# A change to a kernel

A Trainium2 kernel in Tile for eight cores. Each change is traced through the code before it is run; then its result is given, and at the end why.

## The inputs

From the reference program:

~~~python
D_MODEL = 2048
BATCH = 1
SEQ = 512
DEPTH = 1
GRID_W = 64
CTX_LEN = 256
N_HEADS = 16
QK_NOPE = 128
QK_ROPE = 64
V_DIM = 128
Q_LORA = 512
KV_LORA = 512
ROPE_THETA = 10000.0
N_FOURIER_GROUPS = 4
FOURIER_GROUP_DIM = 256
FOURIER_DIM = N_FOURIER_GROUPS * FOURIER_GROUP_DIM
KV_END = KV_LORA + QK_ROPE
IN_SPLITS = (KV_LORA, KV_END, KV_END + Q_LORA, KV_END + Q_LORA + FOURIER_DIM,
             KV_END + Q_LORA + FOURIER_DIM + D_MODEL)
IN_DIM = KV_END + Q_LORA + FOURIER_DIM + 2 * D_MODEL
PEER_HEADS = 8
N_KEYS = 128
N_EXPERTS = N_KEYS * N_KEYS
PEER_KEY_DIM = 256
PEER_HALF = PEER_KEY_DIM // 2
PEER_TOPK = 16
Q_BLOCK = 128
TOKEN_BLOCK = 128
DEEPNORM_ALPHA = (2.0 * DEPTH) ** 0.25
DEEPNORM_BETA = (8.0 * DEPTH) ** -0.25
EPS = 1e-6
kernel_name = 'hybrid_mla_fnet_peer_dit_block'
_drawn_inputs = setup_float32
def setup_float32(seed: int = 0) -> dict:
    key = jax.random.key(0)
    ks = jax.random.split(key, 24)
    L, D = DEPTH, D_MODEL
    def nrm(k, shape, s):
        return jax.random.normal(k, shape, jnp.float32) * s
    return {
        'x': nrm(ks[0], (BATCH, SEQ, D), 1.0),
        'c': nrm(ks[1], (BATCH, D), 1.0),
        'ctx': nrm(ks[2], (BATCH, CTX_LEN, D), 1.0),
        'c_ctx': nrm(ks[3], (D,), 1.0),
        'w_mod': nrm(ks[4], (L, D, 6 * D), 0.5 * D ** -0.5),
        'b_mod': nrm(ks[5], (L, 6 * D), 0.01),
        'w_in': nrm(ks[6], (L, D, IN_DIM), D ** -0.5),
        'b_in': nrm(ks[7], (L, IN_DIM), 0.01),
        'q_norm_g': 1.0 + nrm(ks[8], (L, Q_LORA), 0.01),
        'w_uq': nrm(ks[9], (L, Q_LORA, N_HEADS * (QK_NOPE + QK_ROPE)), Q_LORA ** -0.5),
        'kv_norm_g': 1.0 + nrm(ks[10], (L, KV_LORA), 0.01),
        'w_ukv': nrm(ks[11], (L, KV_LORA, N_HEADS * (QK_NOPE + V_DIM)), KV_LORA ** -0.5),
        'w_o_mla': nrm(ks[12], (L, N_HEADS * V_DIM, D), (N_HEADS * V_DIM) ** -0.5),
        'w_fourier': nrm(ks[13], (L, FOURIER_DIM, D), FOURIER_DIM ** -0.5),
        'w_out': nrm(ks[14], (L, D, D), DEEPNORM_BETA * D ** -0.5),
        'ln1_g': 1.0 + nrm(ks[15], (L, D), 0.01),
        'ln1_b': nrm(ks[16], (L, D), 0.01),
        'peer_wq': nrm(ks[17], (L, D, PEER_HEADS * PEER_KEY_DIM), D ** -0.5),
        'peer_keys': nrm(ks[18], (L, PEER_HEADS, 2, N_KEYS, PEER_HALF), PEER_HALF ** -0.5),
        'peer_u': nrm(ks[19], (L, N_EXPERTS, D), D ** -0.5),
        'peer_v': nrm(ks[20], (L, N_EXPERTS, D), DEEPNORM_BETA * PEER_HEADS ** -0.5),
        'ln2_g': 1.0 + nrm(ks[21], (L, D), 0.01),
        'ln2_b': nrm(ks[22], (L, D), 0.01),
    }
def setup_float32(seed=0):
    import zlib
    import numpy as np
    out = dict(_drawn_inputs(seed))
    spreads = {}
    factors = {'ctx': 8.0,
     'c_ctx': 6.689,
     'b_mod': 8.0,
     'b_in': 8.0,
     'q_norm_g': 8.0,
     'w_uq': 8.0,
     'kv_norm_g': 8.0,
     'ln1_g': 29.01,
     'ln1_b': 30.325,
     'ln2_g': 30.124,
     'ln2_b': 31.216,
     'peer_wq': 8.0,
     'peer_keys': 8.0,
     'peer_u': 8.0,
     'peer_v': 8.0}
    for name, (base, spread) in spreads.items():
        noise = np.random.default_rng([zlib.crc32(name.encode()), seed]).standard_normal(out[name].shape)
        drawn = base * np.exp(spread * noise) if base else spread * noise
        out[name] = __import__('jax').numpy.asarray(drawn.astype(out[name].dtype))
    for name, factor in factors.items():
        out[name] = (out[name] * factor).astype(out[name].dtype)
    return out
def setup_inputs():
    return {k: jnp.asarray(v).astype(jnp.bfloat16) for k, v in setup_float32(0).items()}
~~~

## The kernel

This version passes the check below. Parts that the changes do not touch are left out, as marked.

~~~python
import math
import numpy as np
import concourse.bass as bass
import concourse.tile as tile
from concourse import mybir
F32 = mybir.dt.float32
F16 = mybir.dt.float16
BF = mybir.dt.bfloat16
I32 = mybir.dt.int32
U32 = mybir.dt.uint32
AF = mybir.ActivationFunctionType
ALU = mybir.AluOpType
AX = mybir.AxisListType
RG = [list(range(8))]
ALL = ("core_a", "core_b", "hbm")
EPS = 1e-6
ALPHA = 2.0 ** 0.25
KB = 1024
def input_shard_spec():
    return {
        "w_uq": (None, None, ALL),
        "w_ukv": (None, None, ALL),
        "w_o_mla": (None, None, ALL),
        "w_fourier": (None, None, ALL),
        "peer_wq": (None, None, ALL),
        "peer_keys": (None, ALL, None, None, None),
        "peer_u": (None, ALL, None),
        "peer_v": (None, ALL, None),
    }
def _tables():
# ... lines 31 to 35 left out
    sel = np.zeros((64, 5, 128), np.float16)
    sel4 = np.zeros((64, 4), np.float32)
    row = np.arange(64)
    rk = (row % 16) // 2
# ... lines 40 to 47 left out
    t["iota"] = np.broadcast_to(np.arange(128, dtype=np.float16), (128, 128)).copy()
    row = np.repeat(np.arange(8, dtype=np.float32), 64)
    col = np.tile(np.arange(64, dtype=np.float32), 8)
    inv = (10000.0 ** (-np.arange(0, 32, 2, dtype=np.float32) / 32)).astype(np.float32)
    ang = np.concatenate([row[:, None] * inv, col[:, None] * inv], -1)
    cos, sin = np.cos(ang), np.sin(ang)
    idx = (p % 64) // 2
    t["ropeq"] = np.stack([cos.T[idx], sin.T[idx]], 1).astype(np.float32)
    kr = np.zeros((8, 128, 2, 96), np.float32)
    kr[:, :, 0, 64:] = 1.0
    for r in range(8):
        tok = (np.arange(4)[:, None] * 128 + r * 16 + np.arange(16)[None, :]).reshape(-1)
        kr[r, :, 0, 0:64] = cos[tok].T[idx]
        kr[r, :, 1, 0:64] = sin[tok].T[idx]
    t["ropek"] = kr
    rot = np.zeros((64, 2, 128), np.float32)
    for q in range(128):
        m = q % 64
        rot[m, 0, q] = 1.0
        rot[m ^ 1, 1, q] = -1.0 if m % 2 == 0 else 1.0
    t["rotc"] = rot
    n = np.arange(512)
    ph = 2 * np.pi * (np.outer(n, n) % 512) / 512
    c, s = np.cos(ph) / math.sqrt(512), np.sin(ph) / math.sqrt(512)
    cs = np.zeros((2, 128, 4, 512), np.float16)
    for h in range(2):
        sl = slice(h * 256, h * 256 + 256)
        full = np.concatenate([c[:, sl], -s[:, sl]], 1)
        cs[h] = full.reshape(4, 128, 512).transpose(1, 0, 2)
    t["dfts"] = cs
    n = np.arange(256)
    ph = 2 * np.pi * (np.outer(n, n) % 256) / 256
    cc = np.concatenate([np.cos(ph) / 16, np.sin(ph) / 16], 1)
    t["dftc"] = cc.reshape(2, 128, 512).transpose(1, 0, 2).astype(np.float16).copy()
    return t
LIFE = {
    "wKV": (18432, 0, 1.1), "wQ": (16384, 0, 1.3), "ropek": (768, 0, 1.2), "rotc": (1024, 0, 1.2), "wmod1": (16384, 0, 0), "xo": (4096, 0, 0), "xn": (8192, 0, 0.3), "hx32": (6144, 0.4, 0.5),
    "hxp": (6144, 0.4, 1.3), "hxs": (2048, 0.4, 1.2), "bC1": (2176, 0, 1.3), "lok": (1536, 1.1, 1.2), "krl": (384, 1.1, 1.2), "krs": (384, 1.1, 1.2),
    "krt": (768, 1.15, 1.2), "xsk": (1536, 1.1, 1.2), "sqk": (1536, 1.1, 1.2), "xgk": (1536, 1.1, 1.2), "loq": (1024, 1.3, 2), "xsq": (1024, 1.3, 2),
    "sqq": (1024, 1.3, 2), "xgq": (1024, 1.3, 2), "hxA": (16384, 0.6, 4.94),
    "wG": (24576, 0, 4.94),
    "ltsk": (1728, 1.15, 2.2), "ltsq": (1024, 1.3, 2.2), "latk": (13824, 1.15, 3.9), "latq": (8192, 1.3, 3),
    "dftc": (2048, 0, 2.5), "dfts": (4096, 0, 2.5), "fsb": (2048, 2, 2.5), "acs": (4096, 2, 2.5), "ysb": (1024, 2.4, 2.9),
    "yall": (8192, 2.4, 5.3), "gates": (4096, 4, 5.5), "wuq": (3072, 0, 3), "wukv": (4096, 0, 3.1), "ropeq": (4096, 0, 3),
    "ropew": (2048, 0.3, 3), "qT": (2048, 3, 4.9), "kT": (3072, 3, 4.9), "qr": (1024, 3, 4.9), "qa": (2048, 3, 5.5),
    "qb": (2048, 3, 5.5), "vsb": (4096, 3, 4.9), "pT0": (8192, 4, 4.9), "pT1": (8192, 4, 4.9), "pe0": (1536, 4, 4.9),
    "pe1": (1536, 4, 4.9), "pe2": (1536, 4, 4.9), "osb0": (1024, 4, 5), "osb1": (1024, 4.8, 5), "oall0": (8192, 4.5, 5.4),
    "oall1": (8192, 4.9, 5.4), "wo": (8192, 2, 5.4), "wf": (4096, 2, 5.3), "wmod2": (32768, 1.4, 4.55), "bmod2": (2048, 1.4, 4.55),
    "m2s": (4096, 4, 4.9), "csl2": (1024, 0, 4.9), "m2all": (4096, 4, 5.3), "m2hl": (4096, 4.55, 5.3), "sel": (1280, 2, 5.3), "g1b": (4096, 4, 8.2), "g2c": (1024, 4, 12),
    "wout0": (16384, 4.6, 7), "wout1": (16384, 4.6, 7), "wout2": (16384, 4.95, 7), "wout3": (16384, 4.95, 7), "xr": (2048, 2, 8.2),
    "us0": (4096, 4.6, 8.9), "us1": (4096, 4.6, 8.9), "us2": (4096, 4.6, 8.9), "us3": (4096, 4.6, 8.9), "us4": (4096, 4.95, 8.9), "us5": (4096, 4.95, 8.9), "us6": (4096, 4.95, 8.9), "us7": (4096, 4.95, 8.9), "mg": (2048, 5.3, 6.5),
    "mall": (2048, 5.3, 7), "lnrow": (4096, 2, 8.5), "lnc": (1024, 2, 12), "y1": (4096, 6.5, 8.6), "x1": (4096, 8.2, 9.7),
# ... lines 100 to 107 left out
}
LIFE["krT"] = (1536, 3.9, 4.9)
LIFE["ma"] = (2048, 5, 5.5)
for _e in range(16):
# ... lines 112 to 137 left out
def kernel(tc, ins, outs):
    nc = tc.nc
    out = outs[0]
    tabs = {k: nc.inline_tensor(v, name="tab_" + k) for k, v in _tables().items()}
    ET = mybir.EngineType
    with tc.sbuf_pool(name="big", bufs=1) as big, tc.sbuf_pool(name="sm", bufs=1) as sm, \
            tc.psum_pool(name="ps", bufs=8) as psp:
        with tc.manual_schedule(engines={ET.PE, ET.Activation, ET.DVE, ET.SP}):
            _body(tc, nc, ins, out, tabs, big, sm, psp)
def _body(tc, nc, ins, out, tabs, big, sm, psp):
    V, S, G, PE, DQ = nc.vector, nc.scalar, nc.gpsimd, nc.tensor, nc.sync
    offs = _place(195 * KB)
    seq = {}
    sync = mybir.DependencyInfo(mybir.DependencyClass.Sync, mybir.DependencyReason.DATA)
    def bc(ap, shape):
        return ap.to_broadcast(shape)
    def gather(dst, src, pat, kind="repeat", stream=None):
        with tc.collective(replica_groups=RG, shared_outs=[dst], sems=1, stream=stream) as cc:
            (recv,) = cc.sems
            inc = cc.remote_dma_broadcast_einops(dst, src, remote_sem=recv, **{kind: pat})
            cc.wait_inc(recv, inc, acquire=[dst])
    def T(shape, dt, name, bufs=1):
        key = name
        if bufs > 1 and name + "0" in offs:
            n = seq.get(name, 0)
            seq[name] = n + 1
            key = name + str(n % bufs)
        if key in offs:
            return big.tile(shape, dt, offset=offs[key], name=key, tag=key)
        return sm.tile(shape, dt, name=name, tag=name, bufs=bufs)
    def PS(shape, dt=F32):
        n = 1
        for d in shape[1:]:
            n *= d
        full = 512 if dt == F32 else 1024
        assert n <= full
        t = psp.tile([128, full], dt, name="ps", tag="ps")
        v = t[0:shape[0], 0:n]
        if len(shape) == 3:
            v = v.rearrange("p (a b) -> p a b", a=shape[1])
        elif len(shape) == 4:
            v = v.rearrange("p (a b c) -> p a b c", a=shape[1], b=shape[2])
        return v
    bigs = []
    def D(o, i, after=None, lim=3):
        d = DQ.dma_start(o, i)
        if after is not None:
            tc.add_manual_dep(d.ins, after.ins.name, sync, reason="prefetch gate")
        if len(bigs) >= lim:
            tc.add_manual_dep(d.ins, bigs[-lim].ins.name, sync, reason="prefetch depth")
        bigs.append(d)
        return d
    fillq = []
    def fill(n):
        while n > 0 and fillq:
            try:
                next(fillq[0])
                n -= 1
            except StopIteration:
                fillq.pop(0)
    pid_a = nc.scalar.partition_id()
    xo = T([96, 2048], BF, "xo")
    for a in range(4):
        S.dma_start(xo[a * 16:(a + 1) * 16, :], ins["x"][0, bass.ds(pid_a * 16 + a * 128, 16), :])
    S.dma_start(xo[64:96, :], ins["ctx"][0, bass.ds(pid_a * 32, 32), :])
    wmod1 = T([128, 16, 512], BF, "wmod1")
    wmv = ins["w_mod"][0].rearrange("(k p) n -> p k n", p=128)
    for q in range(4):
        S.dma_start(wmod1[:, q * 4:q * 4 + 4, :], wmv[:, q * 4:q * 4 + 4, bass.ds(pid_a * 512, 512)])
    c2 = T([32, 128], BF, "c2")
    DQ.dma_start(c2[0:16, :], ins["c"][0].rearrange("(k p) -> k p", p=128))
    DQ.dma_start(c2[16:32, :], ins["c_ctx"].rearrange("(k p) -> k p", p=128))
    ident = T([128, 128], F32, "ident")
    DQ.dma_start(ident[:], tabs["ident"][:])
    gkv = T([8, 128], BF, "gkv")
    DQ.dma_start(gkv[0:4, :], ins["kv_norm_g"][0].rearrange("(k p) -> k p", p=128))
    DQ.dma_start(gkv[4:8, :], ins["q_norm_g"][0].rearrange("(k p) -> k p", p=128))
    bC1 = T([1, 1088], BF, "bC1")
    DQ.dma_start(bC1[:], ins["b_in"][0:1, 0:1088])
    pid = nc.sync.partition_id()
    grp = pid // 2
    half = pid % 2
    bmod1 = T([1, 512], BF, "bmod1")
    DQ.dma_start(bmod1[:], ins["b_mod"][0:1, bass.ds(pid * 512, 512)])
    ropek = T([128, 2, 96], F32, "ropek")
    DQ.dma_start(ropek[:], tabs["ropek"][bass.ds(pid, 1)].rearrange("o p a b -> (o p) a b"))
    rotc = T([64, 2, 128], F32, "rotc")
    DQ.dma_start(rotc[:], tabs["rotc"][:])
    wKV = T([128, 16, 576], BF, "wKV")
    wQ = T([128, 16, 512], BF, "wQ")
    winv = ins["w_in"][0].rearrange("(k p) n -> p k n", p=128)
    def loadKV(q, after=None):
        D(wKV[:, q * 4:q * 4 + 4, :], winv[:, q * 4:q * 4 + 4, 0:576], after=after)
    loadKV(0)
    identb = T([128, 128], BF, "identb")
    identh = T([128, 128], F16, "identh")
    ones = T([1, 512], F16, "ones")
    V.memset(ones[:], 1.0)
    nhalf = T([128, 1], F32, "nhalf")
    V.memset(nhalf[:], -0.5)
    zrow = T([1, 512], F16, "zrow")
    V.memset(zrow[:], 0.0)
    ones32 = T([128, 128], F32, "ones32")
    G.memset(ones32[:], 1.0)
    def rstd_of(dst, src, n, scale=1.0, tag="rs"):
        t = T([128, 1], F32, tag + "_t")
        V.tensor_scalar(out=t[0:n], in0=src, scalar1=scale, scalar2=EPS, op0=ALU.mult, op1=ALU.add)
        G.tensor_tensor(out=dst, in0=t[0:n], in1=nhalf[0:n], op=ALU.pow)
    th = T([32, 128], F32, "th")
    S.activation(th[:], c2[:], AF.Tanh, scale=0.5)
    V.tensor_scalar(out=th[:], in0=th[:], scalar1=0.5, scalar2=0.5, op0=ALU.mult, op1=ALU.add)
    V.tensor_tensor(out=th[:], in0=th[:], in1=c2[:], op=ALU.mult)
    cps = PS([128, 32])
    PE.transpose(cps, th[:], ident[0:32, 0:32])
    csl = T([128, 16, 4], F16, "csl")
    V.tensor_copy(csl[:, :, 0:2], cps.rearrange("p (c k) -> p k c", c=2))
    V.tensor_tensor(out=csl[:, :, 2:4], in0=cps.rearrange("p (c k) -> p k c", c=2), in1=csl[:, :, 0:2], op=ALU.subtract)
    csl2 = T([128, 16, 32], F16, "csl2")
    G.memset(csl2[:], 0.0)
    V.tensor_copy(csl2[:, :, 0], csl[:, :, 0])
    V.tensor_copy(csl2[:, :, 1], csl[:, :, 2])
    brh2 = T([1, 32], F16, "brh2")
    V.memset(brh2[:], 0.0)
# ... lines 261 to 268 left out
        V.bn_stats(out=st[:, q, :], in_=xo[:, q * 512:(q + 1) * 512])
    mv1 = T([96, 2], F32, "mv1")
    V.bn_aggr(out=mv1[:], in_=st[:])
# ... lines 272 to 276 left out
        V.tensor_scalar(out=xn[:, sl], in0=xo[:, sl], scalar1=mv1[:, 0:1], scalar2=rs1[:], op0=ALU.subtract, op1=ALU.mult)
# ... lines 278 to 285 left out
    def xnt(b4):
        tp = PS([128, 4, 96])
        for j in range(4):
            k = b4 * 4 + j
            PE.transpose(tp[:, j, :], xn[:, k * 128:(k + 1) * 128], ident[0:96, 0:96])
        tps.append(tp)
# ... lines 292 to 303 left out
    V.tensor_tensor(out=m1c[:].rearrange("p c j -> p j c"), in0=mps[:, :, 0:2], in1=m1l[:], op=ALU.add)
# ... lines 305 to 312 left out
        loadKV(q, after=m1i if q == 1 else None)
# ... lines 314 to 320 left out
    def loadG(j, base):
        for q in range(2):
            D(wG[:, q * 8:q * 8 + 8, j * 256:(j + 1) * 256], winv[:, q * 8:q * 8 + 8, bass.ds(base, 256)])
    loadG(0, grp * 256 + 1088)
    wuq = T([128, 4, 384], BF, "wuq")
    D(wuq[:], ins["w_uq"][0].rearrange("(k p) n -> p k n", p=128))
# ... lines 327 to 330 left out
    dfts = T([128, 4, 512], F16, "dfts")
    D(dfts[:], tabs["dfts"][bass.ds(half, 1)].rearrange("o p a b -> (o p) a b"))
    ropeq = T([128, 2, 512], F32, "ropeq")
    D(ropeq[:], tabs["ropeq"][:])
    loadG(1, pid * 256 + 2112)
    loadG(2, pid * 256 + 4160)
    pk = [PS([128, 2, 192]), PS([128, 2, 192])]
    pkr = PS([64, 192])
    for t in pk:
        PE.matmul(t.rearrange("p a b -> p (a b)"), lhsT=ones[:, 0:128], rhs=zrow[:, 0:384], start=True, stop=False)
    PE.matmul(pkr, lhsT=ones[:, 0:64], rhs=zrow[:, 0:192], start=True, stop=False)
    for j in range(4):
        PE.matmul(pk[j // 2][:, j % 2, 0:96], lhsT=bC1[:, j * 128:(j + 1) * 128], rhs=ones[:, 0:96], start=False, stop=False)
    PE.matmul(pkr[:, 0:96], lhsT=bC1[:, 512:576], rhs=ones[:, 0:96], start=False, stop=False)
    PE.transpose(mt2, m1all[:], ident[0:64, 0:64])
    modc = T([128, 2, 2, 16], F32, "modc")
    for c in range(2):
        mv = mt2.rearrange("p (q r c j) -> p q r c j", q=2, r=4, c=2)
        V.tensor_copy(modc[:, c, 0, :].rearrange("p (r j) -> p r j", r=4), mv[:, 0, :, c, :])
        V.tensor_scalar(out=modc[:, c, 1, :].rearrange("p (r j) -> p r j", r=4), in0=mv[:, 1, :, c, :],
                        scalar1=1.0, scalar2=None, op0=ALU.add)
    hx32 = T([128, 16, 96], F32, "hx32")
    hxp = T([128, 16, 192], F16, "hxp")
    hxs = T([128, 16, 64], F16, "hxs")
    for b4 in range(4):
        ks = slice(b4 * 4, b4 * 4 + 4)
        for (c, lo, hi) in ((0, 0, 64), (1, 64, 96)):
            n = hi - lo
            V.tensor_tensor(out=hx32[:, ks, lo:hi], in0=tps[b4][:, :, lo:hi],
                            in1=bc(modc[:, c, 1, ks].unsqueeze(2), [128, 4, n]), op=ALU.mult)
            V.tensor_tensor(out=hx32[:, ks, lo:hi], in0=hx32[:, ks, lo:hi],
                            in1=bc(modc[:, c, 0, ks].unsqueeze(2), [128, 4, n]), op=ALU.add)
        S.copy(hxp[:, ks, 0:96], hx32[:, ks, :])
        G.tensor_tensor(out=hxp[:, ks, 96:192], in0=hx32[:, ks, :], in1=hxp[:, ks, 0:96], op=ALU.subtract)
        S.copy(hxs[:, ks, :], hxp[:, ks, 0:64])
    hxA = T([128, 8, 16, 64], F16, "hxA")
    gather(hxA[:], hxs[:], "R p k t -> S p R k t", stream="x")
    def rms(xs, sq, n, tag):
        pss = PS([128, n])
        for j in range(4):
            PE.matmul(pss, lhsT=ones32[:], rhs=sq[:, j, :], start=(j == 0), stop=(j == 3))
        t = T([128, n], F32, tag + "_t")
        V.tensor_scalar(out=t[:], in0=pss, scalar1=1.0 / 512, scalar2=EPS, op0=ALU.mult, op1=ALU.add)
        rr = T([128, n], F32, tag + "_r")
        G.tensor_tensor(out=rr[:], in0=t[:], in1=bc(nhalf[:], [128, n]), op=ALU.pow)
        return rr
    for k in range(16):
        for j in range(4):
            PE.matmul(pk[j // 2][:, j % 2, :], lhsT=wKV[:, k, j * 128:(j + 1) * 128], rhs=hxp[:, k, :], start=False, stop=(k == 15 and j % 2 == 1))
        PE.matmul(pkr, lhsT=wKV[:, k, 512:576], rhs=hxp[:, k, :], start=False, stop=(k == 15))
    lok = T([128, 4, 96], F32, "lok")
    xsk = T([128, 4, 96], F32, "xsk")
    sqk = T([128, 4, 96], F32, "sqk")
    xgk = T([128, 4, 96], F32, "xgk")
    krl = T([64, 96], F32, "krl")
    krs = T([64, 96], F32, "krs")
    for b in range(2):
        js = slice(b * 2, b * 2 + 2)
        S.copy(lok[:, js, :], pk[b][:, :, 96:192])
        V.tensor_tensor(out=xsk[:, js, :], in0=pk[b][:, :, 0:96], in1=lok[:, js, :], op=ALU.add)
        S.activation(sqk[:, js, :], xsk[:, js, :], AF.Square)
    S.copy(krl[:], pkr[:, 96:192])
    V.tensor_tensor(out=krs[:], in0=pkr[:, 0:96], in1=krl[:], op=ALU.add)
    V.tensor_tensor(out=xgk[:], in0=xsk[:], in1=bc(gcol[:, 0:4].unsqueeze(2), [128, 4, 96]), op=ALU.mult)
    pq = PS([128, 4, 128])
    PE.matmul(pq.rearrange("p a b -> p (a b)"), lhsT=ones[:, 0:128], rhs=zrow[:], start=True, stop=False)
    for j in range(4):
        PE.matmul(pq[:, j, 0:64], lhsT=bC1[:, 576 + j * 128:704 + j * 128], rhs=ones[:, 0:64], start=False, stop=False)
    def c1q(ks):
        for k in ks:
            for j in range(4):
                PE.matmul(pq[:, j, :].rearrange("p (z t) -> p z t", z=2), lhsT=wQ[:, k, j * 128:(j + 1) * 128],
                          rhs=hxp[:, k, :].rearrange("p (z t) -> p z t", z=2)[:, :, 0:64], start=False, stop=(k == 15 and j == 3))
    c1q(range(6))
    rrk = rms(xsk, sqk, 96, "rk")
    pab = PS([128, 2, 96])
    for z in range(2):
        PE.matmul(pab[:, z, :], lhsT=rotc[:, z, :], rhs=krs[:], start=True, stop=True)
    ltsk = T([128, 864], F16, "ltsk")
    krt = T([128, 2, 96], F32, "krt")
    V.tensor_tensor(out=krt[:], in0=pab, in1=ropek[:], op=ALU.mult)
    V.tensor_tensor(out=ltsk[:, 384:480], in0=krt[:, 0, :], in1=krt[:, 1, :], op=ALU.add)
    V.tensor_tensor(out=xgk[:], in0=xgk[:], in1=bc(rrk[:].unsqueeze(1), [128, 4, 96]), op=ALU.mult)
    S.copy(ltsk[:, 0:384].rearrange("p (a b) -> p a b", a=4), xgk[:])
    V.tensor_tensor(out=ltsk[:, 480:864].rearrange("p (a b) -> p a b", a=4), in0=xgk[:],
                    in1=ltsk[:, 0:384].rearrange("p (a b) -> p a b", a=4), op=ALU.subtract)
    latk = T([128, 8, 864], F16, "latk")
    gather(latk[:], ltsk[:], "R p a -> S p R a", stream="l")
    c1q(range(6, 16))
    loq = T([128, 4, 64], F32, "loq")
    xsq = T([128, 4, 64], F32, "xsq")
    sqq = T([128, 4, 64], F32, "sqq")
    xgq = T([128, 4, 64], F32, "xgq")
    S.copy(loq[:], pq[:, :, 64:128])
    V.tensor_tensor(out=xsq[:], in0=pq[:, :, 0:64], in1=loq[:], op=ALU.add)
    S.activation(sqq[:], xsq[:], AF.Square)
    V.tensor_tensor(out=xgq[:], in0=xsq[:], in1=bc(gcol[:, 4:8].unsqueeze(2), [128, 4, 64]), op=ALU.mult)
    wmod2 = T([128, 16, 1024], BF, "wmod2")
    for q in range(8):
        D(wmod2[:, q * 2:q * 2 + 2, :], wmv[:, q * 2:q * 2 + 2, bass.ds(pid * 1024 + 4096, 1024)])
    bmod2 = T([1, 1024], BF, "bmod2")
    DQ.dma_start(bmod2[:], ins["b_mod"][0:1, bass.ds(pid * 1024 + 4096, 1024)])
    hnat = lambda ap: ap.rearrange("p r (a i) -> p a r i", a=4)
    fsb = T([128, 2, 512], F16, "fsb")
    def fproj(ct):
        ps = PS([128, 4, 8, 16])
        PE.matmul(ps.rearrange("p a r i -> p (a r i)"), lhsT=bG[:, ct * 128:ct * 128 + 128], rhs=ones[:], start=True, stop=False)
        for k in range(16):
            PE.matmul(ps, lhsT=wG[:, k, ct * 128:ct * 128 + 128], rhs=hnat(hxA[:, :, k, :]), start=False, stop=(k == 15))
        V.tensor_copy(fsb[:, ct, :], ps.rearrange("p a r i -> p (a r i)"))
    fproj(0)
    rrq = rms(xsq, sqq, 64, "rq")
    V.tensor_tensor(out=xgq[:], in0=xgq[:], in1=bc(rrq[:].unsqueeze(1), [128, 4, 64]), op=ALU.mult)
    ltsq = T([128, 2, 256], F16, "ltsq")
    S.copy(ltsq[:, 0, :].rearrange("p (a b) -> p a b", a=4), xgq[:])
    V.tensor_tensor(out=ltsq[:, 1, :].rearrange("p (a b) -> p a b", a=4), in0=xgq[:], in1=ltsq[:, 0, :].rearrange("p (a b) -> p a b", a=4), op=ALU.subtract)
    latq = T([128, 8, 512], F16, "latq")
    gather(latq[:], ltsq[:].rearrange("p a b -> p (a b)"), "R p a -> S p R a", stream="q")
    wo = T([128, 16, 256], BF, "wo")
    wf = T([128, 8, 256], BF, "wf")
    sel = T([64, 5, 128], F16, "sel")
    sel4 = T([64, 4], F32, "sel4")
    xr = T([128, 1024], BF, "xr")
# ... lines 454 to 479 left out
        for ct in range(2):
# ... lines 481 to 493 left out
    def gate_gen(gt):
        ps = PS([128, 4, 8, 16])
        PE.matmul(ps.rearrange("p a r i -> p (a r i)"), lhsT=bG[:, 256 + gt * 128:384 + gt * 128], rhs=ones[:], start=True, stop=False)
        for k in range(16):
            PE.matmul(ps, lhsT=wG[:, k, 256 + gt * 128:384 + gt * 128], rhs=hnat(hxA[:, :, k, :]), start=False, stop=(k == 15))
            if k % 4 == 3 and k < 15:
                yield
        S.activation(gates[:, gt, :], ps.rearrange("p a r i -> p (a r i)"), AF.Tanh, scale=0.5)
        yield
    m2all = T([64, 1024], F32, "m2all")
# ... lines 504 to 506 left out
        m2s = T([128, 1024], F32, "m2s")
# ... lines 508 to 529 left out
        V.tensor_scalar(out=sc2c[:].rearrange("p (r j) -> p r j", r=2), in0=ps[:, :, 2:4].rearrange("p j r -> p r j"), scalar1=1.0, scalar2=None, op0=ALU.add)
        m2hl = T([64, 2, 1024], F16, "m2hl")
        G.tensor_copy(m2hl[:, 0, :], m2all[:])
        G.tensor_tensor(out=m2hl[:, 1, :], in0=m2all[:], in1=m2hl[:, 0, :], op=ALU.subtract)
# ... lines 534 to 549 left out
    def issue_u(e):
        us[e] = T([128, 2048], BF, "us", bufs=8)
        D(us[e][:], uv[:, e, :])
    uengine = [0]
    def u_gen(e):
        ut = T([128, 16, 128], BF, "uT%d" % e)
        uT[e] = ut
        for q in range(2):
            tp = PS([128, 8, 128], BF)
            for j in range(8):
                k = q * 8 + j
                PE.transpose(tp[:, j, :], us[e][:, k * 128:(k + 1) * 128], identb[:])
            (V.tensor_copy if uengine[0] and q else S.copy)(ut[:, q * 8:(q + 1) * 8, :], tp)
            if q == 1 and e + 8 < 16:
                issue_u(e + 8)
            yield
    ropew = T([128, 4, 2, 128], BF, "ropew")
    for h in range(2):
        src = wuq[:, :, h * 192 + 128:h * 192 + 192]
        V.tensor_copy(ropew[:, :, 0, h * 64:(h + 1) * 64], src)
        sv = src.rearrange("p k (a b) -> p k a b", b=2)
        dv = ropew[:, :, 1, h * 64:(h + 1) * 64].rearrange("p k (a b) -> p k a b", b=2)
        V.tensor_scalar(out=dv[:, :, :, 0], in0=sv[:, :, :, 1], scalar1=-1.0, scalar2=None, op0=ALU.mult)
        V.tensor_copy(dv[:, :, :, 1], sv[:, :, :, 0])
    qT = T([128, 2, 512], F16, "qT")
    kT = T([128, 2, 768], F16, "kT")
    vsb = T([96, 8, 256], F16, "vsb")
    qr = T([128, 512], F16, "qr")
    def kproj(h, hf):
        ps = PS([128, 4, 96])
        n = 0
        for c in range(4):
            for hl in range(2):
                PE.matmul(ps, lhsT=wukv[:, c, h * 256:h * 256 + 128], rhs=latk[:, hf * 4:hf * 4 + 4, hl * 480 + c * 96:hl * 480 + (c + 1) * 96],
                          start=(n == 0), stop=(n == 7))
                n += 1
        V.tensor_copy(kT[:, h, hf * 384:(hf + 1) * 384].rearrange("p (a b) -> p a b", a=4), ps)
    def vproj(r):
        ps = PS([96, 2, 128])
        for c in range(4):
            PE.matmul(ps, lhsT=latk[:, r, c * 96:(c + 1) * 96],
                      rhs=wukv[:, c, :].rearrange("p (h d) -> p h d", h=2)[:, :, 128:256], start=(c == 0), stop=(c == 3))
        (S.copy if r % 2 else V.tensor_copy)(vsb[:, r, :].rearrange("p (h d) -> p h d", h=2), ps)
    def qproj(lhs):
        ps = PS([128, 4, 8, 16])
        n = 0
        for c in range(4):
            for hl in range(2):
                PE.matmul(ps, lhsT=lhs(c), rhs=hnat(latq[:, :, hl * 256 + c * 64:hl * 256 + (c + 1) * 64]), start=(n == 0), stop=(n == 7))
                n += 1
        return ps.rearrange("p a r i -> p (a r i)")
    for h in range(2):
        for hf in range(2):
            kproj(h, hf)
    S.copy(qT[:, 0, :], qproj(lambda c: wuq[:, c, 0:128]))
    qa = T([128, 512], F32, "qa")
    qb = T([128, 512], F32, "qb")
    pa = qproj(lambda c: ropew[:, c, 0, :])
    V.tensor_tensor(out=qa[:], in0=pa, in1=ropeq[:, 0, :], op=ALU.mult)
    pb = qproj(lambda c: ropew[:, c, 1, :])
    V.tensor_tensor(out=qb[:], in0=pb, in1=ropeq[:, 1, :], op=ALU.mult)
    V.tensor_tensor(out=qr[:], in0=qa[:], in1=qb[:], op=ALU.add)
    S.copy(qT[:, 1, :], qproj(lambda c: wuq[:, c, 192:320]))
    for r in range(8):
        vproj(r)
    krT = T([128, 8, 96], F16, "krT")
    G.tensor_copy(krT[:], latk[:, :, 384:480])
    g1b = T([128, 1024], F32, "g1b")
    g2c = T([128, 256], F32, "g2c")
    fillq.extend([gate_gen(0), mod2_gen(), gate_gen(1), gate_gen(2), bcast2_gen(), gate_gen(3)])
    SC = 192.0 ** -0.5
# ... lines 621 to 624 left out
    def scores(u):
        h, qt = u // 4, u % 4
        qs = slice(qt * 128, (qt + 1) * 128)
        hs = slice(h * 64, h * 64 + 64)
        s2 = [PS([128, 384]), PS([128, 384])]
        mx = T([128, 2], F32, "mx", bufs=3)
        for hf in range(2):
            PE.matmul(s2[hf], lhsT=qT[:, h, qs], rhs=kT[:, h, hf * 384:(hf + 1) * 384], start=True, stop=False)
            PE.matmul(s2[hf].rearrange("p (a b) -> p a b", a=4), lhsT=qr[hs, qs], rhs=krT[hs, hf * 4:hf * 4 + 4, :], start=False, stop=True)
            V.reduce_max(out=mx[:, hf:hf + 1], in_=s2[hf], axis=AX.X)
        nb = T([128, 1], F32, "nb", bufs=3)
        V.tensor_scalar(out=nb[:], in0=mx[:, 0:1], scalar1=mx[:, 1:2], scalar2=-SC, op0=ALU.max, op1=ALU.mult)
        pe = T([128, 768], F16, "pe", bufs=3)
        es = T([128, 2], F32, "es", bufs=3)
        for hf in range(2):
            S.activation(pe[:, hf * 384:(hf + 1) * 384], s2[hf], AF.Exp, scale=SC, bias=nb[:], accum_out=es[:, hf:hf + 1])
        st_[u] = (pe, es)
    def finish(u):
        h, qt = u // 4, u % 4
        qs = slice(qt * 128, (qt + 1) * 128)
        pe, es = st_[u]
        ri = T([128, 1], F32, "ri", bufs=3)
        V.tensor_tensor(out=ri[:], in0=es[:, 0:1], in1=es[:, 1:2], op=ALU.add)
        V.reciprocal(out=ri[:], in_=ri[:])
        V.tensor_scalar(out=pe[:], in0=pe[:], scalar1=ri[:], scalar2=None, op0=ALU.mult)
        tp = PS([96, 8, 128], F16)
        for r in range(8):
            PE.transpose(tp[:, r, :], pe[:, r * 96:(r + 1) * 96], identh[:])
        V.tensor_copy(pT[h][:, :, qs], tp)
    def pv(h):
        ps = PS([128, 512])
        for r in range(8):
            PE.matmul(ps, lhsT=vsb[:, r, h * 128:(h + 1) * 128], rhs=pT[h][:, r, :], start=(r == 0), stop=(r == 7))
        S.copy(osb[h][:], ps)
        gather(oall[h][:], osb[h][:], "R p b -> S p R b", stream="o%d" % h)
    wout = []
    wov = ins["w_out"][0].rearrange("(k p) n -> p k n", p=128)
    def load_wout(q):
        t = T([128, 4, 2048], BF, "wout%d" % q)
        for k in range(4):
            D(t[:, k:k + 1, :], wov[:, q * 4 + k:q * 4 + k + 1, :])
        wout.append(t)
# ... lines 667 to 688 left out
    py = [PS([128, 512]), PS([128, 512])]
# ... lines 690 to 692 left out
    for ct in range(2):
        for g in range(8):
            PE.matmul(py[ct], lhsT=wo[:, g * 2, ct * 128:(ct + 1) * 128], rhs=oall[0][:, g, :], start=(g == 0), stop=False)
    for ct in range(2):
# ... lines 697 to 699 left out
        V.scalar_tensor_tensor(out=mb[ct][:], in0=gates[:, 2 + ct, :], scalar=1.0, in1=pyb[ct].rearrange("p a b -> p (a b)"), op0=ALU.add, op1=ALU.mult)
    for ct in range(2):
# ... lines 702 to 704 left out
        V.scalar_tensor_tensor(out=ma[:], in0=gates[:, ct, :], scalar=1.0, in1=py[ct], op0=ALU.add, op1=ALU.mult)
        V.tensor_tensor(out=mg[:, :, ct, :].rearrange("p s (a i) -> p a s i", a=4), in0=ma[:].rearrange("p (a s i) -> p a s i", a=4, s=8),
                        in1=mb[ct][:].rearrange("p (a s i) -> p a s i", a=4, s=8), op=ALU.add)
# ... lines 708 to 732 left out
        V.bn_aggr(out=sm2[:], in_=sst[:])
        V.scalar_tensor_tensor(out=sm2[:, 1:2], in0=sm2[:, 0:1], scalar=sm2[:, 0:1], in1=sm2[:, 1:2], op0=ALU.mult, op1=ALU.add)
        fill(f)
        pp = PS([128, 2])
        PE.matmul(pp, lhsT=pr[:], rhs=sm2[:], start=True, stop=True)
# ... lines 738 to 740 left out
        V.scalar_tensor_tensor(out=nv[:], in0=mm[:, 0:1], scalar=mm[:, 0:1], in1=mm[:, 1:2], op0=ALU.mult, op1=ALU.subtract)
# ... lines 742 to 750 left out
        V.tensor_tensor(out=y1[:, sl], in0=pw[n], in1=g1b[:, sl], op=ALU.mult)
        V.scalar_tensor_tensor(out=y1[:, sl], in0=xr[:, sl], scalar=ALPHA, in1=y1[:, sl], op0=ALU.mult, op1=ALU.add)
        V.bn_stats(out=sst1[:, n, :], in_=y1[:, sl])
# ... lines 754 to 774 left out
    def hfk(k):
        return hnat(hfq[(k // 4) % 2][:, :, (k // 8) * 4 + k % 4, :])
    KORD = [0, 1, 2, 3, 8, 9, 10, 11, 4, 5, 6, 7, 12, 13, 14, 15]
# ... lines 778 to 781 left out
    def load_v(q):
        t = T([128, 4, 2048], BF, "v%d" % q)
        for k in range(4):
            D(t[:, k:k + 1, :], vv[:, q * 4 + k:q * 4 + k + 1, :])
        vt.append(t)
# ... lines 787 to 804 left out
    def act(e):
        ps = PS([128, 4, 8, 16])
        for k in range(16):
            PE.matmul(ps, lhsT=uT[e][:, k, :], rhs=hfk(k), start=(k == 0), stop=(k == 15))
        S.activation(cf[:, e, :], ps.rearrange("p a r i -> p (a r i)"), AF.Gelu)
# ... lines 810 to 819 left out
    NEG = -3.0e38
# ... lines 821 to 845 left out
    V.tensor_scalar(out=xf[:, 0], in0=xf[:, 0], scalar1=128.0, scalar2=None, op0=ALU.mult)
# ... lines 847 to 859 left out
        V.max(out=top[:, tt, 0:8], in_=cand[:, 0, tt, :])
    for tt in range(4):
        wk = T([128, 54], F32, "wk2", bufs=4)
        V.match_replace(out=wk[:], in_to_replace=top[:, tt, 0:8], in_values=cand[:, 0, tt, :], imm_value=NEG)
        V.max(out=top[:, tt, 8:16], in_=wk[:])
    ex = T([128, 4, 16], F32, "ex")
    V.tensor_tensor(out=ex[:], in0=top[:], in1=bc(top[:, :, 0:1], [128, 4, 16]), op=ALU.subtract)
# ... lines 867 to 870 left out
        V.tensor_tensor(out=eq[:], in0=bc(cand[:, 0, tt, :].unsqueeze(1), [128, 16, 54]), in1=bc(top[:, tt, :].unsqueeze(2), [128, 16, 54]), op=ALU.is_equal)
# ... lines 872 to 877 left out
    V.tensor_reduce(out=es4[:], in_=ex[:], op=ALU.add, axis=AX.X)
    V.reciprocal(out=es4[:], in_=es4[:])
    V.tensor_tensor(out=idw[:, 1], in0=ex[:], in1=bc(es4[:].unsqueeze(2), [128, 4, 16]), op=ALU.mult)
# ... lines 881 to 894 left out
    V.tensor_scalar(out=ii[:], in0=ii[:], scalar1=7, scalar2=None, op0=ALU.arith_shift_right)
# ... lines 896 to 898 left out
    V.scalar_tensor_tensor(out=i2f[:], in0=i1f[:], scalar=-128.0, in1=ird[:, 0, :], op0=ALU.mult, op1=ALU.add)
    Ws = T([128, 8, 16, 64], F16, "Ws")
    def onehot(t4):
        ps = PS([128, 4, 128])
        for j in range(4):
            t = t4 * 4 + j
            A_ = T([128, 128], F16, "ohA", bufs=16)
            V.tensor_scalar(out=A_[:], in0=iota[:], scalar1=i1f[:, t:t + 1], scalar2=ird[:, 1, t:t + 1], op0=ALU.is_equal, op1=ALU.mult)
            B_ = T([128, 128], F16, "ohB", bufs=16)
            V.tensor_scalar(out=B_[:], in0=iota[:], scalar1=i2f[:, t:t + 1], scalar2=None, op0=ALU.is_equal)
            PE.matmul(ps[:, j, :], lhsT=B_[:], rhs=A_[:], start=True, stop=True)
        S.copy(Ws[:].rearrange("p s x t -> p t (s x)")[:, t4 * 4:t4 * 4 + 4, :], ps)
# ... lines 911 to 924 left out
        V.tensor_tensor(out=cv, in0=cv, in1=hnat(Wr[:, :, e, :]), op=ALU.mult)
    z_ = T([128, 4, 256], F16, "z")
    def reduce_cols(po, tt, cbs, stream):
        ocs = [z_[cb * 16:(cb + 1) * 16, tt, :] for cb in cbs]
        ics = [po[:, cb * 256:(cb + 1) * 256] for cb in cbs]
        with tc.collective(replica_groups=RG, shared_outs=ocs, shared_ins=ics, sems=1, stream=stream) as cc:
            (recv,) = cc.sems
            inc = 0
            for o, i in zip(ocs, ics):
                inc += cc.remote_dma_broadcast_einops(o, i, remote_sem=recv, reduce="R (S i) d -> S i d", op=ALU.add)
            cc.wait_inc(recv, inc, acquire=ocs, acquire_for_writing=ics)
    def finalize(tt):
        y2 = T([128, 256], F32, "y2", bufs=2)
        V.tensor_tensor(out=y2[:], in0=z_[:, tt, :], in1=g2c[:], op=ALU.mult)
        V.scalar_tensor_tensor(out=y2[:], in0=x1c[:, tt, :], scalar=ALPHA, in1=y2[:], op0=ALU.mult, op1=ALU.add)
        lnorm(y2, y2, pair8, 1, 2)
        V.tensor_tensor(out=y2[:], in0=y2[:], in1=lnc[:, 0, :], op=ALU.mult)
        ob = T([128, 256], BF, "ob", bufs=2)
        V.tensor_tensor(out=ob[:], in0=y2[:], in1=lnc[:, 1, :], op=ALU.add)
# ... lines 944 to 976 left out
~~~

## The check

Each version is built for the chip and then run in the instruction-level simulator with its race detector on. The run must end, and the outputs must be finite and agree with the reference within bounds. A version can fail by a data race, a semaphore race, a deadlock, NaN or inf, wrong values, a read of memory that it has not written, or a refusal by the build. The simulator fills memory that was never written with NaN and refuses most reads of bytes that still belong to an earlier tile. Tile gives a tile its slot at its first write; tiles of one tag take their slots in the order in which the code first writes them, while other ready work may be reordered; a deadlock over slots is found when the kernel is built.

## Change 1, to the kernel above

~~~diff
--- before.py
+++ after.py
@@ -60,9 +60,9 @@
         kr[r, :, 0, 0:64] = cos[tok].T[idx]
         kr[r, :, 1, 0:64] = sin[tok].T[idx]
     t["ropek"] = kr
-    rot = np.zeros((64, 2, 128), np.float32)
+    rot = np.zeros((128, 2, 128), np.float32)
     for q in range(128):
-        m = q % 64
+        m = 64 + q % 64
         rot[m, 0, q] = 1.0
         rot[m ^ 1, 1, q] = -1.0 if m % 2 == 0 else 1.0
     t["rotc"] = rot
@@ -89,11 +89,11 @@
     "ltsk": (1728, 1.15, 2.2), "ltsq": (1024, 1.3, 2.2), "latk": (13824, 1.15, 3.9), "latq": (8192, 1.3, 3),
     "dftc": (2048, 0, 2.5), "dfts": (4096, 0, 2.5), "fsb": (2048, 2, 2.5), "acs": (4096, 2, 2.5), "ysb": (1024, 2.4, 2.9),
     "yall": (8192, 2.4, 5.3), "gates": (4096, 4, 5.5), "wuq": (3072, 0, 3), "wukv": (4096, 0, 3.1), "ropeq": (4096, 0, 3),
-    "ropew": (2048, 0.3, 3), "qT": (2048, 3, 4.9), "kT": (3072, 3, 4.9), "qr": (1024, 3, 4.9), "qa": (2048, 3, 5.5),
+    "ropew": (2048, 0.3, 3), "qT": (2048, 3, 4.9), "kT": (3072, 3, 4.9), "qr": (2048, 3, 4.9), "qa": (2048, 3, 5.5),
     "qb": (2048, 3, 5.5), "vsb": (4096, 3, 4.9), "pT0": (8192, 4, 4.9), "pT1": (8192, 4, 4.9), "pe0": (1536, 4, 4.9),
     "pe1": (1536, 4, 4.9), "pe2": (1536, 4, 4.9), "osb0": (1024, 4, 5), "osb1": (1024, 4.8, 5), "oall0": (8192, 4.5, 5.4),
     "oall1": (8192, 4.9, 5.4), "wo": (8192, 2, 5.4), "wf": (4096, 2, 5.3), "wmod2": (32768, 1.4, 4.55), "bmod2": (2048, 1.4, 4.55),
-    "m2s": (4096, 4, 4.9), "csl2": (1024, 0, 4.9), "m2all": (4096, 4, 5.3), "m2hl": (4096, 4.55, 5.3), "sel": (1280, 2, 5.3), "g1b": (4096, 4, 8.2), "g2c": (1024, 4, 12),
+    "m2s": (4096, 4, 4.55), "csl2": (1024, 0, 4.55), "m2all": (4096, 4, 5.3), "m2hl": (4096, 4.55, 5.3), "sel": (1280, 2, 5.3), "g1b": (4096, 4, 8.2), "g2c": (1024, 4, 12),
     "wout0": (16384, 4.6, 7), "wout1": (16384, 4.6, 7), "wout2": (16384, 4.95, 7), "wout3": (16384, 4.95, 7), "xr": (2048, 2, 8.2),
     "us0": (4096, 4.6, 8.9), "us1": (4096, 4.6, 8.9), "us2": (4096, 4.6, 8.9), "us3": (4096, 4.6, 8.9), "us4": (4096, 4.95, 8.9), "us5": (4096, 4.95, 8.9), "us6": (4096, 4.95, 8.9), "us7": (4096, 4.95, 8.9), "mg": (2048, 5.3, 6.5),
     "mall": (2048, 5.3, 7), "lnrow": (4096, 2, 8.5), "lnc": (1024, 2, 12), "y1": (4096, 6.5, 8.6), "x1": (4096, 8.2, 9.7),
@@ -196,32 +196,34 @@
             except StopIteration:
                 fillq.pop(0)
     pid_a = nc.scalar.partition_id()
-    xo = T([96, 2048], BF, "xo")
-    for a in range(4):
-        S.dma_start(xo[a * 16:(a + 1) * 16, :], ins["x"][0, bass.ds(pid_a * 16 + a * 128, 16), :])
-    S.dma_start(xo[64:96, :], ins["ctx"][0, bass.ds(pid_a * 32, 32), :])
     wmod1 = T([128, 16, 512], BF, "wmod1")
     wmv = ins["w_mod"][0].rearrange("(k p) n -> p k n", p=128)
-    for q in range(4):
+    def loadM1(q):
         S.dma_start(wmod1[:, q * 4:q * 4 + 4, :], wmv[:, q * 4:q * 4 + 4, bass.ds(pid_a * 512, 512)])
+    loadM1(0)
+    loadM1(1)
     c2 = T([32, 128], BF, "c2")
     DQ.dma_start(c2[0:16, :], ins["c"][0].rearrange("(k p) -> k p", p=128))
     DQ.dma_start(c2[16:32, :], ins["c_ctx"].rearrange("(k p) -> k p", p=128))
     ident = T([128, 128], F32, "ident")
     DQ.dma_start(ident[:], tabs["ident"][:])
+    pid = nc.sync.partition_id()
+    grp = pid // 2
+    half = pid % 2
+    xo = T([96, 2048], BF, "xo")
+    for a in range(4):
+        DQ.dma_start(xo[a * 16:(a + 1) * 16, :], ins["x"][0, bass.ds(pid * 16 + a * 128, 16), :])
+    DQ.dma_start(xo[64:96, :], ins["ctx"][0, bass.ds(pid * 32, 32), :])
     gkv = T([8, 128], BF, "gkv")
     DQ.dma_start(gkv[0:4, :], ins["kv_norm_g"][0].rearrange("(k p) -> k p", p=128))
     DQ.dma_start(gkv[4:8, :], ins["q_norm_g"][0].rearrange("(k p) -> k p", p=128))
     bC1 = T([1, 1088], BF, "bC1")
     DQ.dma_start(bC1[:], ins["b_in"][0:1, 0:1088])
-    pid = nc.sync.partition_id()
-    grp = pid // 2
-    half = pid % 2
     bmod1 = T([1, 512], BF, "bmod1")
     DQ.dma_start(bmod1[:], ins["b_mod"][0:1, bass.ds(pid * 512, 512)])
     ropek = T([128, 2, 96], F32, "ropek")
     DQ.dma_start(ropek[:], tabs["ropek"][bass.ds(pid, 1)].rearrange("o p a b -> (o p) a b"))
-    rotc = T([64, 2, 128], F32, "rotc")
+    rotc = T([128, 2, 128], F32, "rotc")
     DQ.dma_start(rotc[:], tabs["rotc"][:])
     wKV = T([128, 16, 576], BF, "wKV")
     wQ = T([128, 16, 512], BF, "wQ")
@@ -245,6 +247,8 @@
         G.tensor_tensor(out=dst, in0=t[0:n], in1=nhalf[0:n], op=ALU.pow)
     th = T([32, 128], F32, "th")
     S.activation(th[:], c2[:], AF.Tanh, scale=0.5)
+    loadM1(2)
+    loadM1(3)
     V.tensor_scalar(out=th[:], in0=th[:], scalar1=0.5, scalar2=0.5, op0=ALU.mult, op1=ALU.add)
     V.tensor_tensor(out=th[:], in0=th[:], in1=c2[:], op=ALU.mult)
     cps = PS([128, 32])
@@ -335,13 +339,13 @@
     loadG(1, pid * 256 + 2112)
     loadG(2, pid * 256 + 4160)
     pk = [PS([128, 2, 192]), PS([128, 2, 192])]
-    pkr = PS([64, 192])
+    pkr = PS([128, 192])
     for t in pk:
         PE.matmul(t.rearrange("p a b -> p (a b)"), lhsT=ones[:, 0:128], rhs=zrow[:, 0:384], start=True, stop=False)
-    PE.matmul(pkr, lhsT=ones[:, 0:64], rhs=zrow[:, 0:192], start=True, stop=False)
+    PE.matmul(pkr, lhsT=ones[:, 0:128], rhs=zrow[:, 0:192], start=True, stop=False)
     for j in range(4):
         PE.matmul(pk[j // 2][:, j % 2, 0:96], lhsT=bC1[:, j * 128:(j + 1) * 128], rhs=ones[:, 0:96], start=False, stop=False)
-    PE.matmul(pkr[:, 0:96], lhsT=bC1[:, 512:576], rhs=ones[:, 0:96], start=False, stop=False)
+    PE.matmul(pkr[:, 0:96], lhsT=bC1[:, 448:576], rhs=ones[:, 0:96], start=False, stop=False)
     PE.transpose(mt2, m1all[:], ident[0:64, 0:64])
     modc = T([128, 2, 2, 16], F32, "modc")
     for c in range(2):
@@ -365,25 +369,29 @@
         S.copy(hxs[:, ks, :], hxp[:, ks, 0:64])
     hxA = T([128, 8, 16, 64], F16, "hxA")
     gather(hxA[:], hxs[:], "R p k t -> S p R k t", stream="x")
-    def rms(xs, sq, n, tag):
-        pss = PS([128, n])
+    def rms_a(sq, n, tag):
+        pss = PS([n, 1])
         for j in range(4):
-            PE.matmul(pss, lhsT=ones32[:], rhs=sq[:, j, :], start=(j == 0), stop=(j == 3))
-        t = T([128, n], F32, tag + "_t")
-        V.tensor_scalar(out=t[:], in0=pss, scalar1=1.0 / 512, scalar2=EPS, op0=ALU.mult, op1=ALU.add)
-        rr = T([128, n], F32, tag + "_r")
-        G.tensor_tensor(out=rr[:], in0=t[:], in1=bc(nhalf[:], [128, n]), op=ALU.pow)
-        return rr
+            PE.matmul(pss, lhsT=sq[:, j, :], rhs=ones32[:, 0:1], start=(j == 0), stop=(j == 3))
+        rr = T([n, 1], F32, tag + "_r")
+        rstd_of(rr[:], pss, n, 1.0 / 512, tag=tag)
+        dg = T([n, n], F32, tag + "_d")
+        V.tensor_scalar(out=dg[:], in0=ident[0:n, 0:n], scalar1=rr[:], scalar2=None, op0=ALU.mult)
+        return dg
+    def rms_b(dg, n):
+        prr = PS([128, n])
+        PE.matmul(prr, lhsT=ones32[0:n, :], rhs=dg[:], start=True, stop=True)
+        return prr
     for k in range(16):
         for j in range(4):
             PE.matmul(pk[j // 2][:, j % 2, :], lhsT=wKV[:, k, j * 128:(j + 1) * 128], rhs=hxp[:, k, :], start=False, stop=(k == 15 and j % 2 == 1))
-        PE.matmul(pkr, lhsT=wKV[:, k, 512:576], rhs=hxp[:, k, :], start=False, stop=(k == 15))
+        PE.matmul(pkr, lhsT=wKV[:, k, 448:576], rhs=hxp[:, k, :], start=False, stop=(k == 15))
     lok = T([128, 4, 96], F32, "lok")
     xsk = T([128, 4, 96], F32, "xsk")
     sqk = T([128, 4, 96], F32, "sqk")
     xgk = T([128, 4, 96], F32, "xgk")
-    krl = T([64, 96], F32, "krl")
-    krs = T([64, 96], F32, "krs")
+    krl = T([128, 96], F32, "krl")
+    krs = T([128, 96], F32, "krs")
     for b in range(2):
         js = slice(b * 2, b * 2 + 2)
         S.copy(lok[:, js, :], pk[b][:, :, 96:192])
@@ -401,8 +409,8 @@
             for j in range(4):
                 PE.matmul(pq[:, j, :].rearrange("p (z t) -> p z t", z=2), lhsT=wQ[:, k, j * 128:(j + 1) * 128],
                           rhs=hxp[:, k, :].rearrange("p (z t) -> p z t", z=2)[:, :, 0:64], start=False, stop=(k == 15 and j == 3))
-    c1q(range(6))
-    rrk = rms(xsk, sqk, 96, "rk")
+    c1q(range(4))
+    dgk = rms_a(sqk, 96, "rk")
     pab = PS([128, 2, 96])
     for z in range(2):
         PE.matmul(pab[:, z, :], lhsT=rotc[:, z, :], rhs=krs[:], start=True, stop=True)
@@ -410,13 +418,15 @@
     krt = T([128, 2, 96], F32, "krt")
     V.tensor_tensor(out=krt[:], in0=pab, in1=ropek[:], op=ALU.mult)
     V.tensor_tensor(out=ltsk[:, 384:480], in0=krt[:, 0, :], in1=krt[:, 1, :], op=ALU.add)
-    V.tensor_tensor(out=xgk[:], in0=xgk[:], in1=bc(rrk[:].unsqueeze(1), [128, 4, 96]), op=ALU.mult)
+    c1q(range(4, 12))
+    rrk = rms_b(dgk, 96)
+    V.tensor_tensor(out=xgk[:], in0=xgk[:], in1=bc(rrk.unsqueeze(1), [128, 4, 96]), op=ALU.mult)
     S.copy(ltsk[:, 0:384].rearrange("p (a b) -> p a b", a=4), xgk[:])
     V.tensor_tensor(out=ltsk[:, 480:864].rearrange("p (a b) -> p a b", a=4), in0=xgk[:],
                     in1=ltsk[:, 0:384].rearrange("p (a b) -> p a b", a=4), op=ALU.subtract)
     latk = T([128, 8, 864], F16, "latk")
     gather(latk[:], ltsk[:], "R p a -> S p R a", stream="l")
-    c1q(range(6, 16))
+    c1q(range(12, 16))
     loq = T([128, 4, 64], F32, "loq")
     xsq = T([128, 4, 64], F32, "xsq")
     sqq = T([128, 4, 64], F32, "sqq")
@@ -431,16 +441,20 @@
     bmod2 = T([1, 1024], BF, "bmod2")
     DQ.dma_start(bmod2[:], ins["b_mod"][0:1, bass.ds(pid * 1024 + 4096, 1024)])
     hnat = lambda ap: ap.rearrange("p r (a i) -> p a r i", a=4)
+    dgq = None
     fsb = T([128, 2, 512], F16, "fsb")
-    def fproj(ct):
+    def fproj(ct, mid=False):
+        nonlocal dgq
         ps = PS([128, 4, 8, 16])
         PE.matmul(ps.rearrange("p a r i -> p (a r i)"), lhsT=bG[:, ct * 128:ct * 128 + 128], rhs=ones[:], start=True, stop=False)
         for k in range(16):
+            if mid and k == 5:
+                dgq = rms_a(sqq, 64, "rq")
             PE.matmul(ps, lhsT=wG[:, k, ct * 128:ct * 128 + 128], rhs=hnat(hxA[:, :, k, :]), start=False, stop=(k == 15))
         V.tensor_copy(fsb[:, ct, :], ps.rearrange("p a r i -> p (a r i)"))
-    fproj(0)
-    rrq = rms(xsq, sqq, 64, "rq")
-    V.tensor_tensor(out=xgq[:], in0=xgq[:], in1=bc(rrq[:].unsqueeze(1), [128, 4, 64]), op=ALU.mult)
+    fproj(0, True)
+    rrq = rms_b(dgq, 64)
+    V.tensor_tensor(out=xgq[:], in0=xgq[:], in1=bc(rrq.unsqueeze(1), [128, 4, 64]), op=ALU.mult)
     ltsq = T([128, 2, 256], F16, "ltsq")
     S.copy(ltsq[:, 0, :].rearrange("p (a b) -> p a b", a=4), xgq[:])
     V.tensor_tensor(out=ltsq[:, 1, :].rearrange("p (a b) -> p a b", a=4), in0=xgq[:], in1=ltsq[:, 0, :].rearrange("p (a b) -> p a b", a=4), op=ALU.subtract)
@@ -574,7 +588,8 @@
     qT = T([128, 2, 512], F16, "qT")
     kT = T([128, 2, 768], F16, "kT")
     vsb = T([96, 8, 256], F16, "vsb")
-    qr = T([128, 512], F16, "qr")
+    qr = T([128, 2, 512], F16, "qr")
+    G.memset(qr[:], 0.0)
     def kproj(h, hf):
         ps = PS([128, 4, 96])
         n = 0
@@ -608,7 +623,9 @@
     V.tensor_tensor(out=qa[:], in0=pa, in1=ropeq[:, 0, :], op=ALU.mult)
     pb = qproj(lambda c: ropew[:, c, 1, :])
     V.tensor_tensor(out=qb[:], in0=pb, in1=ropeq[:, 1, :], op=ALU.mult)
-    V.tensor_tensor(out=qr[:], in0=qa[:], in1=qb[:], op=ALU.add)
+    for h in range(2):
+        hs = slice(h * 64, h * 64 + 64)
+        V.tensor_tensor(out=qr[hs, h, :], in0=qa[hs, :], in1=qb[hs, :], op=ALU.add)
     S.copy(qT[:, 1, :], qproj(lambda c: wuq[:, c, 192:320]))
     for r in range(8):
         vproj(r)
@@ -625,12 +642,11 @@
     def scores(u):
         h, qt = u // 4, u % 4
         qs = slice(qt * 128, (qt + 1) * 128)
-        hs = slice(h * 64, h * 64 + 64)
         s2 = [PS([128, 384]), PS([128, 384])]
         mx = T([128, 2], F32, "mx", bufs=3)
         for hf in range(2):
             PE.matmul(s2[hf], lhsT=qT[:, h, qs], rhs=kT[:, h, hf * 384:(hf + 1) * 384], start=True, stop=False)
-            PE.matmul(s2[hf].rearrange("p (a b) -> p a b", a=4), lhsT=qr[hs, qs], rhs=krT[hs, hf * 4:hf * 4 + 4, :], start=False, stop=True)
+            PE.matmul(s2[hf].rearrange("p (a b) -> p a b", a=4), lhsT=qr[:, h, qs], rhs=krT[:, hf * 4:hf * 4 + 4, :], start=False, stop=True)
             V.reduce_max(out=mx[:, hf:hf + 1], in_=s2[hf], axis=AX.X)
         nb = T([128, 1], F32, "nb", bufs=3)
         V.tensor_scalar(out=nb[:], in0=mx[:, 0:1], scalar1=mx[:, 1:2], scalar2=-SC, op0=ALU.max, op1=ALU.mult)
~~~

### Trace

1. Hunks in order.
   - `_tables`: `rot` grows to 128 rows, and `m = 64 + q % 64`.
   - LIFE: `qr` goes from 1024 to 2048 bytes; `m2s` and `csl2` end at 4.55, not 4.9.
   - Head: `xo` loads go from `S` to `DQ`, using `pid`, which is now computed earlier. `wmod1` becomes `loadM1(0..3)`, with two calls after the Tanh.
   - `rotc`, `pkr`, `krl`, `krs` go to 128 partitions; weight and bias slices become 448:576.
   - `rms` splits into `rms_a` (PSUM [n,1], tiles `rk_t`/`rk_r`/`rk_d`, `rq_*`) and `rms_b` (PSUM [128,n]).
   - `c1q` is split 4/8/4; `fproj(0, True)` calls `rms_a` at k == 5.
   - `qr` is [128,2,512], zeroed by `G`, filled per head, and contracted over 128 rows in `scores`.

2. Rotation table. For q = 0, m = 64: `rot[64,0,0] = 1` and `rot[65,1,0] = -1`. For q = 1, m = 65: `rot[65,0,1] = 1` and `rot[64,1,1] = 1`. For q = 127, m = 127 and m ^ 1 = 126. Every row lies in 64..127, and parity is that of q, as before. Rows 0..63 are zeros, and the DMA writes all 128 rows of `rotc`. Row size stays 2*128*4 = 1024 bytes, which is the LIFE entry.

3. Does `pkr` now carry the rope columns on rows 64..127? `wKV[:, k, 448:576]` puts column 512 at output row 64 and column 575 at row 127. `bC1[:, 448:576]` gives the matching biases. The opening zero matmul has lhsT `ones[:, 0:128]` and `rhs=zrow[:, 0:192]`, so it starts all 128 rows by 192 columns, and the later matmuls accumulate with start=False. Rows 0..63 hold latent columns 448..511, which are finite. `krl` and `krs` are written on all 128 rows. In `pab` the lower rows meet zeros of `rotc`, so they add exactly 0, and the output still has 128 rows duplicated by q % 64. Values unchanged.

4. Head loads. `pid`, `grp` and `half` are defined before the moved `xo` DMAs and before every printed later use. Rows 0..63 come from four 16-row DMAs and rows 64..95 from `ctx`; that is all 96 rows. The register is SP's and the DMAs are SP's. On the Activation queue the Tanh waits for `c2`, loaded by SP, which waits for nothing on Activation; then `loadM1(2)` and `loadM1(3)` follow. All four slices, k 0..3, 4..7, 8..11 and 12..15, are written before the modulation products, which come after the `csl` preparation in the code. Tile generates the waits. No cycle arises.

5. `rms_a(sqk, 96, "rk")`: for j = 0..3, lhsT [128,96] and rhs `ones32[:, 0:1]` give [96,1], the sum of 512 squares per token. start is set at j = 0 and stop at j = 3. `rstd_of` reads PSUM with VectorE into `t[0:96]`; GpSimd then touches only SBUF (`t`, `nhalf`, `rr`), so the rule in the Trainium skill's PSUM page that GpSimd cannot reach PSUM is kept. `dg = ident[0:96,0:96] * rr` has the rstd on its diagonal and 0 elsewhere; EPS keeps rr finite. `rms_b` computes out[p,t] = sum over k of 1*dg[k,t] = rr[t], shape [128,96]. For the query, n = 64 works the same way. Names and writers are complete: `ident` by DMA, `ones32` by memset.

6. `V.tensor_tensor(... in1=bc(rrk.unsqueeze(1), ...))` reads one PSUM operand and one SBUF operand, `xgk`. The PSUM page of the Trainium skill limits a VectorE instruction to one PSUM tensor input, and this has exactly one. The broadcast [128,1,96] to [128,4,96] is a step-0 view.

7. Can the PSUM pool stall? Around the key part the tiles are `pk` (2), `pkr`, `pq`, `pss`, `pab` and `prr`: seven even if none has been released, with older ones released by reads issued earlier. In `fproj(0, True)`, `ps` is first written by the bias matmul, then `pss` at k = 5 takes another slot; `pq`, `ps`, `pss` and `prr` make four. At k = 5, PE waits for `sqq`, made from `pq` after `c1q(12..15)`, all earlier in the code. VectorE runs `rstd_of` and `dg` before the `fsb` copy, so nothing waits on a later instruction. `pss` being a separate bank, its start flag cannot clear bits of the open `ps` group; likewise `pss` and `pab` against the open `pq`. Each of the three `c1q` ranges uses start=False, and together they cover 0..15 once.

8. Python scope: `dgq = None` stands in `_body` before `fproj`, so `nonlocal dgq` binds. It is set at k == 5, before `rms_b(dgq, 64)`. A later call with `mid` False leaves it alone.

9. `qr` is zeroed by GpSimd over all 2*512 columns, then rows 0..63 of h = 0 and rows 64..127 of h = 1 are overwritten. Both SBUF inputs of each add start at the same partition, 0 or 64, so the VectorE page's different-quadrant warning does not apply. Bytes: 2*512*2 = 2048, the LIFE value. In `scores` u = 0 uses `qr[:, 0, qs]`: rows 64..127 are zero and `krT` there is finite, so they add 0; u = 7 uses h = 1 with rows 0..63 zero. Each sum equals the old 64-row sum.

10. The memset moves the first write of `qr` ahead of `kproj`. Which tiles are used between the old place and the new? Filled earlier and read there are `wukv`, `latk`, `wuq`, `latq`, `ropew` and `ropeq`, with ends 3 or later, against `qr` starting at 3. Does `_place` let tiles touch at 3? Its body is left out. However, `qT[:, 0, :]` also starts at 3 and is written while `latq`, `wuq`, `ropew` and `ropeq` are still to be read, and zero-length lives such as `wmod1` (0, 0) only make sense with inclusive ends. Inclusive ends keep those bytes apart from `qr`.

11. `m2s` and `csl2` now end at 4.55, the same end as `wmod2`, and `m2hl`, computed from the gathered `m2all`, starts at 4.55. So the products and the gather source should be done by 4.55; later tiles start at 4.6. The bodies of `mod2_gen` and the fill calls that decide this are left out, as is the placement that must absorb 1024 more bytes. In the small pool the change replaces full [128,n] `_t` and `_r` rows by [.,1] columns plus a 384-byte and a 256-byte `dg`, so growth there is not in question.

12. Weighing. Every printed write, read, shape and operand rule closes. The riskiest new access is the zero-padded `qr` read over 128 rows, closed by `G.memset(qr[:], 0.0)` ahead of the two half writes. What remains is placement and the shortened lives of `m2s` and `csl2` in unseen lines. The forecast is that the version passes.

Verdict before the run: it passes the check (chance of passing: 86 in 100).

### Result

The version passed the check.

## Why change 1 passed

A near version read memory that it had not written, or went out of bounds:

~~~text
concourse.bass_interp.WorkerFailure: Worker process crashed during simulation: 1 (exit code 1), 2 (exit code 1), 4 (exit code 1), 5 (exit code 1), 6 (exit code 1), 7 (exit code 1)
Worker 1 raised ValueError: xo_117: access pattern [[32768, 4], [1, 32768]] at element offset 0, with 2-byte elements, spans bytes [0, 65536) of each partition, counted from the tensor's first byte there, but the tensor's bytes there are [0, 4096). On trn2 a run past the end does not wrap into the next partition: it lands on whatever is allocated after the tensor in the same one. Keep the access inside the tensor, or allocate one tensor that covers the whole range
[cut]
~~~

From that version to this one:

~~~diff
--- before.py
+++ after.py
@@ -212,6 +212,6 @@
     half = pid % 2
     xo = T([96, 2048], BF, "xo")
-    DQ.dma_start(xo[0:64, :].rearrange("(a i) d -> a i d", a=4),
-                 ins["x"][0].rearrange("(a r i) d -> r a i d", a=4, r=8)[bass.ds(pid, 1)].rearrange("o a i d -> (o a) i d"))
+    for a in range(4):
+        DQ.dma_start(xo[a * 16:(a + 1) * 16, :], ins["x"][0, bass.ds(pid * 16 + a * 128, 16), :])
     DQ.dma_start(xo[64:96, :], ins["ctx"][0, bass.ds(pid * 32, 32), :])
     gkv = T([8, 128], BF, "gkv")
~~~

The place where the near version broke is the moved load of `xo`. Its destination is an SBUF tile of 96 rows by 2048 bf16, 4096 bytes a partition. The passing version fills rows 0 to 63 with four DMAs, `DQ.dma_start(xo[a * 16:(a + 1) * 16, :], ...)`: in each, dim 0 steps one partition and the second dim runs 2048 elements inside the row.

The near version wrote the same rows with one DMA through `xo[0:64, :].rearrange("(a i) d -> a i d", a=4)`. The message shows that view as `[[32768, 4], [1, 32768]]`: 16 rows of 2048 elements folded into one run of 32768, which is 65536 bytes in a partition whose tensor has 4096. The rule comes from the message and from the Trainium skill's DMA page: partitions are taken from dim 0 alone, and a run past the row does not wrap into the next partition. The slices by `a` keep every access inside its row.

The source is equally whole: `pid * 16 + a * 128` for a = 0 to 3 gives this core's four 16-token blocks, and `ctx` fills rows 64 to 95. `pid` is set on the SP queue above these DMAs.

The trace in hindsight. The forecast was right. Step 4 covers the place shown here: four 16-row DMAs plus `ctx` cover all 96 rows. It did not ask whether each destination keeps its partitions in dim 0, the point on which the near version broke. Step 11 rested on left-out lines for `m2s`, `csl2` and the placement, and step 10 inferred inclusive ends of `_place`; the pass shows that neither did harm in the simulator, but not how `_place` counts its ends. A run on a chip: not run.

To carry over. When DMA loads into SBUF are moved or merged, write out each SBUF-side access pattern and check that partitions come from dim 0 only and that the later dims stay inside one row of the tile.
